# A change to a kernel

A Trainium2 kernel in raw Bass. Each change is traced through the code before it is run; then its result is given, and at the end why.

## The inputs

From the reference program:

~~~python
D_MODEL = 1024
BATCH = 1
SEQ = 256
DEPTH = 1
GRID_W = 64
CTX_LEN = 256
EPS = 1e-6
DN_HEADS = 4
DN_DK = 128
DN_DV = 128
DN_KEY = DN_HEADS * DN_DK
DN_VAL = DN_HEADS * DN_DV
DN_CONV = 3
CHUNK = 64
SC_WIDTH = 512
SC_CONV = 3
FN_GROUPS = 4
FN_GROUP_DIM = 128
FN_WIDTH = FN_GROUPS * FN_GROUP_DIM
N_BRANCH = 3
D_FF = ((8 * D_MODEL // 3 + 255) // 256) * 256
IN_SIZES = (2 * DN_KEY + DN_VAL, DN_VAL, 4 * DN_HEADS, 3 * SC_WIDTH, FN_WIDTH)
N_IN = 2 * DN_KEY + DN_VAL + DN_VAL + 4 * DN_HEADS + 3 * SC_WIDTH + FN_WIDTH
DEPTH_2 = 2
HEAD_DIM = 64
ROPE_BASE = 10000.0
CHUNK_2 = 128
D_RET = D_MODEL // 2
D_MLSTM = D_MODEL // 2
H_RET = D_RET // HEAD_DIM
H_MLSTM = D_MLSTM // HEAD_DIM
CONV_W = 3
AB_IN = 4 * D_RET + 4 * D_MLSTM + 4 * H_MLSTM
AB_SPLITS = tuple(int(s) for s in np.cumsum([D_RET] * 4 + [D_MLSTM] * 4))
H_ATTN = D_MODEL // HEAD_DIM
H_KV = 4
GQA_G = H_ATTN // H_KV
WINDOW = 128
BLK = 128
ATTN_IN = D_MODEL + 2 * H_KV * HEAD_DIM
def setup_inputs(seed=0):
    out = dict(first_inputs(seed))
    for name, value in second_inputs(seed + 1).items():
        if name != "x":
            out[name + "_2"] = value
    return out
def setup_inputs(seed=0):
    import zlib
    import numpy as np
    out = dict(_drawn_inputs(seed))
    spreads = {}
    factors = {'ctx': 12.032,
     'c_ctx': 20.693,
     'norm1_g': 6.198,
     'dn_a_log': 2.978,
     'dn_onorm_g': 35.307,
     'b_gate': 8.0,
     'norm2_g': 8.0,
     'final_g': 2.683,
     'norm_w_2': 5.555,
     'ret_norm_w_2': 8.0,
     'mlstm_conv_b_2': 64.0,
     'mlstm_norm_w_2': 46.26,
     'attn_q_norm_w_2': 21.458,
     'attn_k_norm_w_2': 8.0,
     'attn_sink_2': 8.0}
    for name, (base, spread) in spreads.items():
        noise = np.random.default_rng([zlib.crc32(name.encode()), seed]).standard_normal(out[name].shape)
        drawn = base * np.exp(spread * noise) if base else spread * noise
        out[name] = jnp.asarray(drawn.astype(out[name].dtype))
    for name, factor in factors.items():
        out[name] = (out[name] * factor).astype(out[name].dtype)
    return out
~~~

## The kernel

This version passes the check below. Parts that the changes do not touch are left out, as marked.

~~~python
import numpy as np
import concourse.bass as bass
import concourse.mybir as mybir
F32 = mybir.dt.float32
F32R = mybir.dt.float32r
ALU = mybir.AluOpType
ACT = mybir.ActivationFunctionType
AX = mybir.AxisListType
P = 128
D = 1024
KD = D // P
L = 256
T = 2 * L
CH = 128
NC = T // CH
# ... lines 16 to 22 left out
GROUPS = ((0, 8), (8, 8), (16, 6))
MODS = 3 * 24
MODS_FIRST = 9
# ... lines 26 to 31 stand in the diff
                  ("sconv", 12), ("onorm", 1), ("alog", 1), ("dtb", 1), ("eps", 1), ("eps64", 1), ("lgp", 8), ("lgb", 16),
                  ("mconv", 24), ("mcb", 8), ("gateb", 1), ("gatef", 1), ("retn", 4), ("mn", 4), ("qnw", 1), ("knw", 1),
                  ("sink", 16), ("poscol", 2), ("pick", 2), ("unused", 1)):
# ... lines 35 to 43 left out
CALL, NCALL = _columns((("ident", P), ("mean_d", P), ("ones", P), ("mean_128", P), ("mean_64", P), ("big_f", P),
                        ("big_b", P)))
C1, NC1 = _columns((("lev_f", (LV - 1) * 64), ("lev_b", (LV - 1) * 64), ("id64", 64), ("dft_ch", 2 * P), ("dft_tok", 4 * L)))
# ... lines 47 to 53 stand in the diff
ALL_POOL = ("z", "scc", "sx", "sb", "fn", "mg", "mv", "mo")
def make_plan():
    tile, chunks, entries, entry_of, fences = {}, [], [], {}, []
    def add(*key):
        tile[key] = len(tile)
# ... lines 59 to 97 left out
    def mod(count=1):
        for _ in range(count):
            n = mods[0]
            if n < MODS:
                chunk("mod", n)
                direct([("modrow", n)])
            if 0 < n <= MODS:
                add("modcol", n - 1)
            mods[0] += 1
# ... lines 107 to 154 left out
    for b, (gate, y) in enumerate((("g1", "ysc"), ("g2", "yfn"))):
# ... lines 156 to 158 left out
            split("w_gate", 4 * b + j, [(gate, 2 * j), (gate, 2 * j + 1)])
        for j in range(2):
# ... lines 161 to 198 stand in the diff
    add("oss", 1)
    use([("g0", 5)])
    add("osp", 0)
    add("osp", 1)
    split("w_gate", 11, [("g0", 6), ("g0", 7)])
# ... lines 204 to 264 left out
    def front(s):
        two = (2 * s, 2 * s + 1)
# ... lines 267 to 350 left out
def build(nc, dram, out):
# ... lines 352 to 355 left out
    def sb(name, shape, at=None, dt=F32):
        n = int(np.prod(shape[1:]))
        start = words[0] if at is None else at
        assert start + n <= limit, (name, start + n, limit)
        if at is None:
            words[0] += n
        return nc.alloc_sbuf_tensor_at(name, list(shape), dt, offset=base + 4 * start)
# ... lines 363 to 368 left out
    phase_at = words[0]
# ... lines 370 to 376 left out
    tiny = sb("tiny", [P, 320])
# ... lines 378 to 389 left out
    arena = words[0]
    def S(name):
        a, b = SMALL[name]
        return small[:, a:b]
# ... lines 394 to 403 left out
    qk = sb("qk", [P, 8, T], arena)
# ... lines 405 to 408 left out
    a2 = arena + 12288
# ... lines 410 to 415 left out
    fch = sb("fch", [P, 2, 4, 2, P], a2)
    fy = sb("fy", [P, 4, L], a2 + 6696)
    sgate = sb("sgate", [P, KD, L], a2 + 2600)
    rows = sb("rows", [P, 4, T], arena + 8192)
    sqr = sb("sqr", [P, 2, T], arena + 10240)
# ... lines 421 to 435 stand in the diff
    ogate = sqh[:, :, 0:L]
    zsave = sb("zsave", [P, 4, L], h_at - 4096)
# ... lines 438 to 520 left out
    def sem(name):
        if name not in named:
            named[name] = nc.alloc_semaphore(name)
        return named[name]
    def full(eng, *key):
        eng.wait_ge(psum_full, tile[key] + 1)
    def evacuated(eng, *key):
        eng.wait_ge(bank_free[tile[key] % BANKS], tile[key] // BANKS + 1)
    def bank(*key):
        return ps[:, tile[key] % BANKS, :]
    def free(ins, *key):
        ins.then_inc(bank_free[tile[key] % BANKS], 1)
# ... lines 533 to 555 left out
    def chunk_of(s):
        return (s, (1, 0, 3, 2)[s])
    def vbf(i):
        return B["vb"][:, i].rearrange("p a b -> p (a b)")
    def softplus_act(act, link, name, r, midway=None):
        act.wait_ge(sem(name + "_x"), 1)
        link(nc.scalar.activation(r[:, 1, :], r[:, 0, :], ACT.Abs))
        nc.scalar.activation(r[:, 1, :], r[:, 1, :], ACT.Exp, scale=-1.0).then_inc(sem(name + "_e"), 1)
# ... lines 564 to 568 left out
        V = nc.vector
# ... lines 570 to 579 left out
    def scan_dve(dve, src, dst, op, start, done):
        V = nc.vector
        for d in range(2):
            rr = slice(32 * d, 32 * d + 32)
            turn = 1 if d == 0 else -1
            for c in range(NC):
                tk = slice(CH * c, CH * c + CH)
# ... lines 587 to 605 left out
    def _(sp):
# ... lines 607 to 610 left out
        for n, ch in enumerate(chunks):
# ... lines 612 to 617 left out
            src = dram[ch["name"]][ch["i"]]
            sp.dma_start(raw[n % RAW][:, 0:src.shape[1]], src).then_inc(landed[n % RAW], 16)
# ... lines 620 to 632 left out
    def _(pool):
        link = linker(pool, "pool", pool_own)
        def lo(e):
            if entries[e]["by"]:
                pool.wait_ge(hi_ready, e + 1)
                nc.gpsimd.tensor_tensor(wl[e % SPLIT][:, 0:entries[e]["words"]], part(e),
                                        wh[e % SPLIT][:, 0:entries[e]["words"]].bitcast(F32),
                                        ALU.subtract).then_inc(lo_ready[1], 1)
# ... lines 641 to 716 left out
    def _(pe):
# ... lines 718 to 720 left out
        def begin(*key):
            t = tile[key]
            assert t == nexts[0], (key, t, nexts[0])
            nexts[0] += 1
            if t >= BANKS:
                pe.wait_ge(bank_free[t % BANKS], t // BANKS)
            return ps[:, t % BANKS, :]
        def close(ins):
            ins.then_inc(psum_full, 1)
# ... lines 730 to 737 left out
        def dense(key, xh, xl, nk, cols, before=None):
# ... lines 739 to 749 left out
        def by_token(what, half):
# ... lines 751 to 754 left out
            for c in range(NC):
                b = begin(what, half, c)
                tk = slice(CH * c, CH * c + CH)
# ... lines 758 to 797 left out
        def mod(count=1):
            for _ in range(count):
                mod_one()
        def square_sum(name, k, src=sqh):
# ... lines 802 to 823 left out
        def group_sums(key, w, src, groups=range(4)):
# ... lines 825 to 835 left out
        def group_spread(key, src, heads=1):
            b = begin(*key)
            for g in range(4):
                rows = (slice(0, P),) if heads == 1 else HALF
                for e, h in enumerate(rows):
                    r = 32 * g + 16 * e
                    ins = nc.tensor.matmul(b[h, P * g:P * g + P], ident[:, r:r + 1].to_broadcast([P, h.stop - h.start]),
                                           src, start=True, stop=True)
# ... lines 844 to 852 left out
        def behind(name, m, src=sqh):
# ... lines 854 to 875 left out
        def ffn(nm, norm_name, halves, early=None, after=None):
            cols = slice(T - L * halves, T)
            xh, xl = lambda k: h_hi[:, k, cols], lambda k: h_lo[:, k, cols]
            for g, (k0, nk) in enumerate(GROUPS):
# ... lines 880 to 893 left out
                for m in range(KD):
                    dense(("fo" + nm, KD * g + m), lambda k: gh[:, k, cols], lambda k: gl[:, k, cols], nk, cols,
                          (lambda k: pe.wait_ge(sem("g_split" + nm), k0 + k + 1)) if m == 0 else None)
# ... lines 897 to 934 left out
                ins = nc.tensor.matmul(b[:, 256 * t:256 * t + 256], fnT[:, g, P * t:P * t + P], K1("dft_ch"),
                                       start=True, stop=True)
# ... lines 937 to 958 left out
        for br, (gate, y, src) in enumerate((("g1", "ysc", scy), ("g2", "yfn", fy))):
# ... lines 960 to 962 left out
            for m in range(KD):
                if m % 4 == 0:
# ... lines 965 to 978 stand in the diff
                for i in hh:
                    r = 32 * d + i
# ... lines 981 to 993 stand in the diff
                    for hf, h in enumerate(HALF):
# ... lines 995 to 1001 stand in the diff
                    if lv == 1:
                        evacuated(pe, "X0T", n)
                    else:
                        evacuated(pe, "ZT", n, lv - 1)
                    b = begin("Y", n, lv)
# ... lines 1007 to 1011 left out
                for n in two:
# ... lines 1013 to 1023 left out
                    b = begin("Z", n, lv)
                    for i in hh:
                        for h in HALF:
# ... lines 1027 to 1032 stand in the diff
                        b = begin("KQ", n)
                        for i in hh:
                            ins = nc.tensor.matmul(b[:, P * i:P * i + P], qk[:, i, tk], qk[:, 4 + i, tk],
                                                   start=True, stop=True)
                        close(ins)
            for n in two:
                evacuated(pe, "ZT", n, LV - 2)
            bs = [begin("Y", n, LV - 1) for n in two]
            for i in hh:
                for d, b in enumerate(bs):
                    near, far = HALF[d], HALF[1 - d]
                    ins = nc.tensor.matmul(b[near, 64 * i:64 * i + 64], B["A"][far, d, i, near],
# ... lines 1045 to 1050 stand in the diff
            bs = [begin("ZT", n, LV - 1) for n in two]
            for i in hh:
                for d, b in enumerate(bs):
                    near = HALF[d]
                    ins = nc.tensor.matmul(b[near, 64 * i:64 * i + 64], Tmc[near, d, i, :], Yc[near, d, i, :],
                                           start=True, stop=True)
# ... lines 1057 to 1102 stand in the diff
            group_sums(("oss", i), CA("mean_128")[:, 0:32], vbf(i))
        for m in range(5, KD):
            hdense(("g0", m), LAT)
# ... lines 1106 to 1128 left out
        for what, src, x in (("rswq", "rq", lq), ("rswk", "rk", lk)):
# ... lines 1130 to 1146 left out
        def scores(what, key, c):
            b = [begin(what, key, e) for e in range(2)]
            tk = slice(CH * c, CH * c + CH)
# ... lines 1150 to 1222 left out
        def rows_of(s):
            cc = chunk_of(s)
            lines = [slice(32 * d, 32 * d + 32) for d in range(2)]
            tk = [slice(CH * c, CH * c + CH) for c in cc]
# ... lines 1227 to 1388 left out
    def _(act):
        link = linker(act, "act", act_own)
        A = nc.scalar.activation
        eps = S("eps")
        modn = [0]
        def hi(e):
# ... lines 1395 to 1399 left out
            A(wh[e % SPLIT][:, 0:x["words"]], part(e), ACT.Copy).then_inc(hi_ready, 1)
        ahead = splitter(hi)
        def mod(count=1):
            for _ in range(count):
                n = modn[0]
                modn[0] += 1
                if n < MODS:
                    full(act, "modrow", n)
                    free(A(modrow[:, n % 2, :], bank("modrow", n)[:, 0:256], ACT.Copy), "modrow", n)
        def square(name, k, nm_res, dst=sqh):
# ... lines 1410 to 1420 left out
        def behind(name, m, of, nm_res, dst=sqh):
# ... lines 1422 to 1425 left out
        def shift(name, nidx, nm_res):
            lay, sec = nidx // 2, 3 * (nidx % 2)
            for k in range(KD):
                act.wait_ge(sem(name + "_mul"), k + 1)
                for r, cc in nm_res:
                    v = 0 if r is res_l else 1
                    ins = A(h_hi[:, k, cc], hraw[:, k % 4, cc], ACT.Identity,
                            bias=mods[:, lay, 8 * sec + k, v:v + 1])
                ins.then_inc(sem(name + "_hi"), 1)
        def decay(d, n):
            if d + n == 0:
                act.wait_ge(sem("ctx2_in"), 32)
            if n < 8:
                A((Wd if d == 0 else Wb)[:, 4 * (n % 2) + n // 2, :], K2("dist_f" if d == 0 else "dist_b"), ACT.Exp,
                  scale=S("lgb")[:, 8 * d + n:8 * d + n + 1])
            else:
                A(QD[:, d, n - 8, :], K2("pos_f" if d == 0 else "pos_b"), ACT.Exp,
                  scale=S("lgp")[:, 2 * (n - 8) + d:2 * (n - 8) + d + 1])
        CT, LT = (res_c, slice(0, L)), (res_l, slice(L, T))
        def final_squares(k):
            A(sqh[:, k, L:T], res_l[:, k, :], ACT.Square)
            A(sqh[:, k, 0:L], res_l[:, k, :], ACT.Square, scale=S("fing")[:, k:k + 1]).then_inc(sem("b1_sq"), 1)
        def ffn(nm, halves, early=None, after=None):
            c0 = T - L * halves
            for g, (k0, nk) in enumerate(GROUPS):
# ... lines 1451 to 1454 left out
                for j in range(k0, k0 + nk + 1):
# ... lines 1456 to 1458 left out
                    if j < k0 + nk:
                        ahead("fa" + nm, j)
                        full(act, "fa" + nm, j)
                        if j >= 4:
                            act.wait_ge(sem("g_split" + nm), j - 3)
# ... lines 1464 to 1466 left out
                    if j > k0:
                        i = j - 1
                        evacuated(act, "fb" + nm, i)
                        A(gh[:, i - k0, c0:T], sil[:, i % 4, c0:T], ACT.Copy).then_inc(sem("g_hi" + nm), 1)
# ... lines 1471 to 1483 left out
        A(S("cvec"), S("cvec"), ACT.Silu).then_inc(sem("cst_ready"), 1)
# ... lines 1485 to 1491 left out
        for m in range(13):
            if m < 12:
# ... lines 1494 to 1500 left out
                lat = bank("qkv", m)[:, 0:L] if only else bank("qkv", m)[:, L:T]
                free(A(cb[:, m % 3, L + 2:L + 2 + 4 * (GRID + 1)].rearrange("p (r w) -> p r w", r=4)[:, :, 0:GRID],
                       lat.rearrange("p (r w) -> p r w", r=4), ACT.Copy), "qkv", m)
            if m >= 1:
                i = m - 1
                dst = qk[:, i, :] if i < 8 else vT[:, i - 8, :]
# ... lines 1507 to 1516 left out
        A(rows[0:64, 0, :], bank("ba", 0)[0:64, :], ACT.Identity, bias=S("dtb")[0:64, :]).then_inc(sem("dsp_x"), 1)
# ... lines 1518 to 1522 left out
        for what in ("z", "scc", "sx", "sb", "fn"):
            for i in range(4):
                if i % 2 and what != "z":
# ... lines 1526 to 1531 left out
                    A(sqr[:, m % 2, cc], qk[:, m, cc], ACT.Square).then_inc(sem("l2_sq"), 1)
# ... lines 1533 to 1554 left out
        A(tiny[:, 64:96].rearrange("p (c x) -> p c x", c=NC)[:, :, 4:8], GT[:, :, 32:36],
          ACT.Exp).then_inc(sem("eG"), 1)
# ... lines 1557 to 1571 left out
        for gate, off, dst in (("g1", 8, gate0), ("g2", 16, sgate)):
            for m in range(8):
                ahead(gate, m)
# ... lines 1575 to 1601 stand in the diff
                    h = HALF[d] if lv == LV - 1 else slice(0, P)
                    full(act, "Y", n, lv)
                    free(A(Yc[h, d], bank("Y", n, lv)[h, 0:256].rearrange("p (h e) -> p h e", h=4), ACT.Copy),
                         "Y", n, lv)
                if lv == 2 and s % 2 == 0:
                    ahead("g0", s, depth=2)
                if lat and lv == 1:
# ... lines 1609 to 1632 stand in the diff
            A(B["vb"][:, i].rearrange("p (h a) b -> p h (a b)", h=2), oacc[:, 2 * i:2 * i + 2, :],
              ACT.Square).then_inc(sem("o_sq"), 1)
# ... lines 1635 to 1640 stand in the diff
        ahead("wo", 0, depth=2)
        mod(2)
        for k in range(KD):
            evacuated(act, "ydn", k)
            A(mgh[:, k, :], merged[:, k, :], ACT.Copy).then_inc(sem("mg_hi"), 1)
# ... lines 1646 to 1655 left out
        A(rc[:, 64:P], bank("ss", "b1")[:, 64:P], ACT.Sqrt, bias=eps).then_inc(sem("fin_eps"), 1)
# ... lines 1657 to 1660 left out
        A(rfin[:], bank("sp", "b1")[:, L:T], ACT.Copy).then_inc(sem("fin_copied"), 1)
        mod(2)
        shift("b1", 2, (CT, LT))
        for what, dst, sc in (("rq", lq, 1.0), ("rk", lk, 0.125)):
# ... lines 1665 to 1670 left out
        A(tin2[:, 0:16], tin2[:, 16:32], ACT.Exp).then_inc(sem("decays"), 1)
# ... lines 1672 to 1707 left out
        def conv_silu(m):
            dst = lq[:, m, :] if m < 4 else lk[:, m - 4, :]
            act.wait_ge(sem("mconv_sum"), m + 1)
            A(dst.rearrange("p (r w) -> p r w", r=2),
              cy2[:, m % 2, 0:2 * (L + 1)].rearrange("p (r w) -> p r w", r=2)[:, :, 0:L], ACT.Silu,
              bias=S("mcb")[:, m:m + 1]).then_inc(sem("mconv_done"), 1)
# ... lines 1714 to 1733 left out
        A(scr[0:64, 0, :], scr[0:64, 1, :], ACT.Identity, bias=S("gatef")[0:64, :]).then_inc(sem("mlf_x"), 1)
# ... lines 1735 to 1746 left out
        def front(s):
            for d in range(2 if s > 0 else 0):
                n = 2 * s + d
                end = CH - 1 if d == 0 else 0
# ... lines 1751 to 1756 left out
            for d in range(2):
# ... lines 1758 to 1762 left out
                A(tin3[:, 8 * d:8 * d + 8], tin3[:, 16 + 8 * d:24 + 8 * d], ACT.Exp).then_inc(sem("mW"), 1)
        front(0)
        act.wait_ge(sem("NS_zero"), 1)
        for s in range(NC):
# ... lines 1767 to 1779 left out
            for d, c in enumerate(chunk_of(s)):
                n = 2 * s + d
                full(act, "MN", n)
                dst = mout[:, :, CH * c:CH * c + CH] if d == 0 else mback[c][:]
# ... lines 1784 to 1794 left out
        for k in range(KD):
            if k >= 4:
                act.wait_ge(sem("mout_ready"), k - 3)
            A(rmh[:, k, :], (rout if k < 4 else mout)[:, k % 4, :], ACT.Copy).then_inc(sem("rm_hi"), 1)
# ... lines 1799 to 1836 left out
        for u in range(16 + 2):
            if u == 1:
                mod(3)
            if u < 16:
# ... lines 1841 to 1846 left out
                A(t4[:, 6:8], t4[:, 8:10], ACT.Exp).then_inc(sem("e_ready"), 1)
# ... lines 1848 to 1854 left out
            if u >= 2:
                w_ = u - 2
                evacuated(act, "ao", w_)
                A(aoh[:, w_ // 2, P * (w_ % 2):P * (w_ % 2) + P], otmp[:, w_ % 2, :],
                  ACT.Copy).then_inc(sem("ao_hi"), 1)
# ... lines 1860 to 1867 left out
    def _(dve):
        link = linker(dve, "dve", dve_own)
        V = nc.vector
        modn = [0]
        def lo(e):
            if entries[e]["by"] == 0:
                dve.wait_ge(hi_ready, e + 1)
                V.tensor_tensor(wl[e % SPLIT][:, 0:entries[e]["words"]], part(e),
                                wh[e % SPLIT][:, 0:entries[e]["words"]].bitcast(F32),
                                ALU.subtract).then_inc(lo_ready[0], 1)
        ahead = splitter(lo)
        def mod(count=1):
            for _ in range(count):
                n = modn[0]
                modn[0] += 1
                if 0 < n <= MODS:
                    n -= 1
                    full(dve, "modcol", n)
                    lay, c = n // 24, n % 24
                    o = 48 * lay + 2 * c
                    bias = S("bmod")[:, o:o + 2].unsqueeze(2).to_broadcast([P, 2, 2])
                    parts = bank("modcol", n)[:, 0:256].rearrange("p (m j r) -> p m r j", m=2, j=4)[:, :, 0:2, :]
                    link(V.tensor_reduce(mods[:, lay, 2 * c:2 * c + 2, :], parts, AX.X, ALU.add))
                    free(V.tensor_tensor(mods[:, lay, 2 * c:2 * c + 2, :], mods[:, lay, 2 * c:2 * c + 2, :], bias,
                                         ALU.add), "modcol", n)
                    if c in (7, 19):
                        evacuated(dve, "modcol", n)
                        i = 2 * lay + (c == 19)
                        sec = 1 if c == 7 else 4
                        g = S("gain")[:, 8 * i:8 * i + 8].unsqueeze(2).to_broadcast([P, KD, 2])
                        link(V.scalar_tensor_tensor(coef[:, i], mods[:, lay, 8 * sec:8 * sec + 8, :], 1.0, g,
                                                    ALU.add, ALU.mult))
# ... lines 1900 to 1933 left out
        def ffn(nm, lay, halves, early=None):
            c0 = T - L * len(halves)
            for g, (k0, nk) in enumerate(GROUPS):
# ... lines 1937 to 1939 left out
                for j in range(k0, k0 + nk + 1):
# ... lines 1941 to 1950 left out
                    if j > k0:
                        i = j - 1
                        dve.wait_ge(sem("g_hi" + nm), i + 1)
                        V.tensor_tensor(gl[:, i - k0, c0:T], sil[:, i % 4, c0:T],
                                        gh[:, i - k0, c0:T].bitcast(F32), ALU.subtract).then_inc(sem("g_split" + nm), 1)
# ... lines 1956 to 1976 left out
        for m in range(12):
# ... lines 1978 to 1982 left out
            conv(cy[:, m % 2, at:], cb[:, m % 3, at:], S("dconv")[:, 3 * m:3 * m + 3], n).then_inc(sem("conv_sum"), 1)
# ... lines 1984 to 2033 left out
            free(V.tensor_tensor(scy[:, i, :], bank("sb", i)[:, 0:L], scy[:, i, :], ALU.mult), "sb", i)
# ... lines 2035 to 2054 left out
        for m in range(KD):
            evacuated(dve, "g2", m)
            full(dve, "yfn", m)
            link(V.tensor_tensor(sgate[:, m, :], bank("yfn", m)[:, 0:L], sgate[:, m, :], ALU.mult))
            free(V.tensor_tensor(merged[:, m, :], merged[:, m, :], sgate[:, m, :], ALU.add), "yfn", m)
        full(dve, "yfn", 7)
# ... lines 2061 to 2071 stand in the diff
                big = CA("big_f" if d == 0 else "big_b")
                evacuated(dve, "GR", n)
                V.tensor_tensor(tiny[:, 168 + 4 * d:172 + 4 * d], GRb[:, d, :, end],
# ... lines 2075 to 2081 stand in the diff
                dve.wait_ge(sem("D"), n + 1)
                full(dve, "KK", n)
# ... lines 2084 to 2090 stand in the diff
                    mask = K1("lev_f" if d == 0 else "lev_b")[h, 0:64].unsqueeze(1).to_broadcast([64, 4, 64])
                    ins = V.tensor_tensor(Xc[h, d, 0], B["A"][h, d, :, h], mask, ALU.mult)
                ins.then_inc(sem("x0_ready"), 1)
                for h in HALF:
                    ins = V.tensor_copy(Ac[h, d], B["A"][h, d, :, h])
                ins.then_inc(sem("blocks"), 1)
# ... lines 2097 to 2115 stand in the diff
                n, c = 2 * s + d, cs[d]
                if lat and (lv, d) == (1, 0):
                    late_decay(1)
                if lat and lv == 2:
# ... lines 2120 to 2126 stand in the diff
                if lv == 4:
                    dve.wait_ge(sem("D"), n + 1)
                    kds = tiny[:, 176 + 4 * d:180 + 4 * d].unsqueeze(2).to_broadcast([P, 4, P])
                    ins = V.tensor_tensor(B["kd"][:, d], ktok[:, c], kds, ALU.mult)
                    if not lat:
# ... lines 2132 to 2138 stand in the diff
            for lv in range(1, LV):
                if lv == 3 and s % 2 == 0:
                    ahead("g0", s, depth=2)
                for d in range(2):
# ... lines 2143 to 2149 left out
                            ins = V.tensor_tensor(B["TT"][h, d, :, h], TTc[h, d], zt[h], ALU.subtract)
                    else:
                        near, far = HALF[d], HALF[1 - d]
                        ins = V.tensor_scalar(B["TT"][near, d, :, far], zt[near], -1.0, None, ALU.mult)
                    free(ins, "ZT", n, lv)
                    if lv < LV - 1:
                        full(dve, "Z", n, lv)
                        free(V.tensor_tensor(Tmc[:, d], Tmc[:, d],
# ... lines 2158 to 2189 stand in the diff
            V.reciprocal(B["kd"][:, i, 0, :], B["kd"][:, i, 0, :]).then_inc(sem("o_inv"), 1)
        for i in range(2):
            full(dve, "osp", i)
            o = oacc[:, 2 * i:2 * i + 2, :]
            free(V.scalar_tensor_tensor(o, o, S("onorm"), bank("osp", i).rearrange("p (h t) -> p h t", h=2),
# ... lines 2195 to 2197 left out
            ahead("g0", 6 + i, depth=1)
        ahead("wo", 0, depth=2)
# ... lines 2200 to 2206 stand in the diff
            V.tensor_tensor(mgl[:, m, :], merged[:, m, :], mgh[:, m, :].bitcast(F32),
                            ALU.subtract).then_inc(sem("mg_split"), 1)
# ... lines 2209 to 2267 left out
        for s in range(NC):
# ... lines 2269 to 2272 left out
            for what, d in jobs:
                c = cc[d]
                full(dve, what, s)
                dst = rout[:, :, CH * c:CH * c + CH]
                src = bank(what, s).rearrange("p (t e) -> p t e", t=4)
# ... lines 2278 to 2342 left out
        for s in range(NC):
            for d, c in enumerate(chunk_of(s)):
                rr = slice(32 * d, 32 * d + 32)
                tk = slice(CH * c, CH * c + CH)
                end = CH * c + (CH - 1 if d == 0 else 0)
# ... lines 2348 to 2372 left out
        def weights(s):
            for g in range(2):
                for d, c in enumerate(chunk_of(s)):
                    n = 2 * s + d
                    end = CH - 1 if d == 0 else 0
                    big = CA("big_b" if d == 0 else "big_f")
# ... lines 2379 to 2444 left out
        for k in range(KD):
# ... lines 2446 to 2448 left out
            V.tensor_tensor(rml[:, k, :], (rout if k < 4 else mout)[:, k % 4, :], rmh[:, k, :].bitcast(F32),
                            ALU.subtract).then_inc(sem("rm_split"), 1)
        def project(what, lay, halves):
            for m in range(KD):
                ahead(what, m, depth=min(SPLIT, KD + 2 - m))
                full(dve, what, m)
                for r, cc in halves:
                    v = 0 if r is res_l else 1
                    src = bank(what, m)[:, cc] if len(halves) == 2 else bank(what, m)[:, 0:L]
# ... lines 2458 to 2569 left out
    for lv in range(LV - 1):
# ... lines 2571 to 2696 left out
    for nm, w1, w2 in (("0", a["w_ffn_in"][0], a["w_ffn_out"][0]), ("1", a["ffn_w_in_2"][0], a["ffn_w_out_2"][0]),
                       ("2", a["ffn_w_in_2"][1], a["ffn_w_out_2"][1])):
# ... lines 2699 to 2702 left out
def kernel(**inputs):
# ... lines 2704 to 2707 left out
    for name, a in layout({k: np.asarray(v) for k, v in inputs.items()}).items():
        a = np.ascontiguousarray(a)
        arrays["in_" + name] = a
        dram[name] = nc.dram_tensor("in_" + name, a.shape, mybir.dt.from_np(a.dtype), kind="ExternalInput").ap()
# ... lines 2712 to 2716 left out
~~~

## The check

Each version is built for the chip and then run in the instruction-level simulator with its race detector on. The run must end, and the outputs must be finite and agree with the reference within bounds. A version can fail by a data race, a semaphore race, a deadlock, NaN or inf, wrong values, a read of memory that it has not written, or a refusal by the build. The simulator fills memory that was never written with NaN and refuses most reads of bytes that still belong to an earlier tile.

## Change 1, to the kernel above

~~~diff
--- before.py
+++ after.py
@@ -26,6 +26,7 @@
 EPS = 1e-6
 BIG = 1e30
 LV = 7
+MOD_LEVELS = (1, 3, 5)
 SMALL = {}
 _n = 0
 for _name, _w in (("cvec", 32), ("bmod", 144), ("gain", 48), ("fing", 8), ("bgate", 24), ("dconv", 36),
@@ -47,7 +48,7 @@
 C2, NC2 = _columns((("rope_c", L), ("rope_s", L), ("swap", P), ("dist_f", P), ("dist_b", P),
                     ("keep_f", P), ("keep_b", P), ("pos_f", P), ("pos_b", P), ("pair", 4 * P), ("pairx", 4 * P), ("hot", 40)))
 def sprinkled(nm, j):
-    return {"1": (2, 4, 8, 10, 14, 18, 20), "2": (2,)}.get(nm, ()).count(j)
+    return {"1": (4, 10, 18), "2": (2,)}.get(nm, ()).count(j)
 RETENTION_NORM = ((), (("rss", 0),), (("rss", 1), ("rsp", 0), ("rss", 2)), (("rsp", 1), ("rss", 3), ("rsp", 2)))
 MLSTM_NORM = ((("mss", 0), ("mss", 1), ("msp", 0)),
               (("mss", 2), ("msp", 1), ("mss", 3), ("msp", 2), ("msp", 3)))
@@ -161,38 +162,49 @@
             chunk("w_scfn", 2 * b + j)
             direct([(y, 4 * j + i) for i in range(4)])
     fence()
-    for s in range(NC):
-        two = (2 * s, 2 * s + 1)
+    for s in range(NC + 1):
+        two, past = (2 * s, 2 * s + 1), (2 * s - 2, 2 * s - 1)
+        if s < NC:
+            for n in two:
+                add("GR", n)
+            for n in two:
+                add("KK", n)
+        if s == 0:
+            mod(4)
+        else:
+            for n in past:
+                add("W", n)
+            for n in past:
+                add("V", n)
+            for n in past:
+                if s > 2:
+                    add("O", n)
+        if s == NC:
+            continue
         for n in two:
-            add("GR", n)
-            add("KK", n)
-        for n in two:
-            mod(2 - n % 2)
             add("X0T", n)
-        mod()
+        for n in past:
+            if s > 0:
+                add("U", n)
         if s % 2 == 0:
             load("w_gate", 8 + s // 2, [("g0", s), ("g0", s + 1)])
-        for lv in range(1, LV):
+        for lv in range(1, LV - 1):
             for n in two:
                 add("Y", n, lv)
             for n in two:
                 add("ZT", n, lv)
-                if lv < LV - 1:
-                    add("Z", n, lv)
+                add("Z", n, lv)
+            if lv in MOD_LEVELS:
+                mod()
             for n in two:
                 if s >= 2 and lv == 1:
                     add("KQ", n)
+        for n in two:
+            add("Y", n, LV - 1)
+        mod()
+        for n in two:
+            add("ZT", n, LV - 1)
         use([("g0", s)])
-        for n in two:
-            add("W", n)
-        for n in two:
-            add("V", n)
-        for n in two:
-            if s >= 2:
-                add("O", n)
-        for n in two:
-            if s < 3:
-                add("U", n)
     split("w_gate", 10, [("g0", 4)])
     entry(KD * P, [("g0", 5)])
     add("oss", 0)
@@ -421,15 +433,16 @@
     l2c = sb("l2c", [P, 2, P], arena + 11264)
     DB = ("A", "Tm", "TT", "X", "Y", "vb", "kd")
     B = {name: sb("d_" + name, [P, 2, 4, CH], a2 + 1024 * i) for i, name in enumerate(DB)}
-    B["E"] = sb("d_E", [P, 2, 4, CH], arena + 8192)
+    E2 = (sb("d_E", [P, 2, 4, CH], arena + 8192), qk[:, 4:8, 0:L].rearrange("p i (d c) -> p d i c", d=2))
     B["aT"] = sb("d_aT", [P, 2, 4, CH], spare)
-    B["wT"] = B["A"]
-    Xc = sb("d_Xc", [P, 2, 2, 4, 64], a2 + 1024 * DB.index("X"))
+    B["wT"] = B["X"]
+    B["new"] = B["vb"]
+    Xc = sb("d_Xc", [P, 2, 2, 4, 64], phase_at + C1["dft_ch"][0])
     Tmc = sb("d_Tmc", [P, 2, 4, 64], a2 + 1024 * DB.index("Tm"))
     TTc = sb("d_TTc", [P, 2, 4, 64], a2 + 1024 * DB.index("Tm") + 512)
     Yc = sb("d_Yc", [P, 2, 4, 64], a2 + 1024 * DB.index("Y"))
     Ac = sb("d_Ac", [P, 2, 4, 64], a2 + 1024 * DB.index("Y") + 512)
-    B["qg"] = B["E"]
+    eGl = lambda s, d: tiny[:, (160, 184)[s % 2] + 4 * d:(164, 188)[s % 2] + 4 * d]
     oacc = sb("oacc", [P, 4, L], a2 + 7168)
     GRb = sb("GRb", [P, 2, 4, CH], arena + 9216)
     St = sb("St", [P, 2, 4, P], a2 + 8192)
@@ -965,14 +978,11 @@
                     w = slot("w_scfn", 2 * br + m // 4)
                 o = P * (m % 4)
                 plain((y, m), lambda k: w[:, 512 * k + o:512 * k + o + P], lambda k: src[:, k, :], 4, L)
-        for s in range(NC):
-            two = (2 * s, 2 * s + 1)
-            lat = s >= 2
+        hh = range(4)
+        def before_blocks(s):
             cs = chunk_of(s)
-            hh = range(4)
-            for n in two:
-                d, c = n % 2, cs[n % 2]
-                tk = slice(CH * c, CH * c + CH)
+            for d in range(2):
+                n, tk = 2 * s + d, slice(CH * cs[d], CH * cs[d] + CH)
                 if n == 0:
                     evacuated(pe, "gt", 0)
                 b = begin("GR", n)
@@ -981,13 +991,64 @@
                     ins = nc.tensor.matmul(b[:, P * i:P * i + P], ident[:, r:r + 1].to_broadcast([P, P]), RM[:, tk],
                                            start=True, stop=True)
                 close(ins)
+            for d in range(2):
+                n, tk = 2 * s + d, slice(CH * cs[d], CH * cs[d] + CH)
                 b = begin("KK", n)
                 for i in hh:
                     ins = nc.tensor.matmul(b[:, P * i:P * i + P], qk[:, i, tk], qk[:, i, tk],
                                            start=True, stop=True)
                 close(ins)
+        def new_values(s):
+            for n in (2 * s, 2 * s + 1):
+                pe.wait_ge(sem("kbg_ready"), n + 1)
+                evacuated(pe, "ZT", n, LV - 1)
+                b = begin("W", n)
+                for i in hh:
+                    ins = nc.tensor.matmul(b[:, P * i:P * i + P], B["X"][:, n % 2, i, :], B["TT"][:, n % 2, i, :],
+                                           start=True, stop=True)
+                close(ins)
+            for n in (2 * s, 2 * s + 1):
+                evacuated(pe, "W", n)
+                pe.wait_ge(sem("ops_ready"), n + 1)
+                if s == 0:
+                    pe.wait_ge(sem("S_zero"), 1)
+                else:
+                    evacuated(pe, "U", n - 2)
+                b = begin("V", n)
+                for i in hh:
+                    nc.tensor.matmul(b[:, P * i:P * i + P], B["TT"][:, n % 2, i, :], B["vb"][:, n % 2, i, :],
+                                     start=True, stop=False)
+                    ins = nc.tensor.matmul(b[:, P * i:P * i + P], B["wT"][:, n % 2, i, :], St[:, n % 2, i, :],
+                                           start=False, stop=True)
+                close(ins)
+            if s >= 2:
+                for n in (2 * s, 2 * s + 1):
+                    evacuated(pe, "V", n)
+                    b = begin("O", n)
+                    for i in hh:
+                        nc.tensor.matmul(b[:, P * i:P * i + P], St[:, n % 2, i, :], E2[s % 2][:, n % 2, i, :],
+                                         start=True, stop=False)
+                        ins = nc.tensor.matmul(b[:, P * i:P * i + P], B["new"][:, n % 2, i, :], B["aT"][:, n % 2, i, :],
+                                               start=False, stop=True)
+                    close(ins)
+        def state_products(s):
+            for n in (2 * s, 2 * s + 1):
+                evacuated(pe, "V", n)
+                b = begin("U", n)
+                for i in hh:
+                    ins = nc.tensor.matmul(b[:, P * i:P * i + P], B["kd"][:, n % 2, i, :], B["new"][:, n % 2, i, :],
+                                           start=True, stop=True)
+                close(ins)
+        for s in range(NC):
+            two = (2 * s, 2 * s + 1)
+            lat = s >= 2
+            cs = chunk_of(s)
+            before_blocks(s)
+            if s == 0:
+                mod(4)
+            else:
+                new_values(s - 1)
             for n in two:
-                mod(2 - n % 2)
                 pe.wait_ge(sem("x0_ready"), n + 1)
                 b = begin("X0T", n)
                 for i in hh:
@@ -995,7 +1056,8 @@
                         ins = nc.tensor.matmul(b[h, 64 * i:64 * i + 64], Xc[h, n % 2, 0, i, :],
                                                ident[h, 64 * hf:64 * hf + 64], start=True, stop=True)
                 close(ins)
-            mod()
+            if s > 0:
+                state_products(s - 1)
             for lv in range(1, LV - 1):
                 for n in two:
                     pe.wait_ge(sem("x_level"), 10 * s + 2 * (lv - 1) + n % 2 + 1)
@@ -1027,6 +1089,8 @@
                             ins = nc.tensor.matmul(b[h, 64 * i:64 * i + 64], Yc[h, n % 2, i, :],
                                                    Tmc[h, n % 2, i, :], start=True, stop=True)
                     close(ins)
+                if lv in MOD_LEVELS:
+                    mod()
                 for n in two:
                     if lat and lv == 1:
                         tk = slice(CH * cs[n % 2], CH * cs[n % 2] + CH)
@@ -1045,6 +1109,7 @@
                                            B["TT"][far, d, i, far], start=True, stop=True)
                     if i == 3:
                         close(ins)
+            mod()
             for n in two:
                 evacuated(pe, "Y", n, LV - 1)
                 evacuated(pe, "Z", n, LV - 2)
@@ -1057,46 +1122,7 @@
                     if i == 3:
                         close(ins)
             hdense(("g0", s), LAT)
-            for n in two:
-                pe.wait_ge(sem("kbg_ready"), n + 1)
-                evacuated(pe, "ZT", n, LV - 1)
-                b = begin("W", n)
-                for i in hh:
-                    ins = nc.tensor.matmul(b[:, P * i:P * i + P], B["X"][:, n % 2, i, :], B["TT"][:, n % 2, i, :],
-                                           start=True, stop=True)
-                close(ins)
-            for n in two:
-                evacuated(pe, "W", n)
-                pe.wait_ge(sem("ops_ready"), n + 1)
-                if s == 0:
-                    pe.wait_ge(sem("S_zero"), 1)
-                else:
-                    evacuated(pe, "U", n - 2)
-                b = begin("V", n)
-                for i in hh:
-                    nc.tensor.matmul(b[:, P * i:P * i + P], B["TT"][:, n % 2, i, :], B["vb"][:, n % 2, i, :],
-                                     start=True, stop=False)
-                    ins = nc.tensor.matmul(b[:, P * i:P * i + P], B["wT"][:, n % 2, i, :], St[:, n % 2, i, :],
-                                           start=False, stop=True)
-                close(ins)
-            if lat:
-                for n in two:
-                    evacuated(pe, "V", n)
-                    b = begin("O", n)
-                    for i in hh:
-                        nc.tensor.matmul(b[:, P * i:P * i + P], St[:, n % 2, i, :], B["qg"][:, n % 2, i, :],
-                                         start=True, stop=False)
-                        ins = nc.tensor.matmul(b[:, P * i:P * i + P], B["Y"][:, n % 2, i, :], B["aT"][:, n % 2, i, :],
-                                               start=False, stop=True)
-                    close(ins)
-            if s < 3:
-                for n in two:
-                    evacuated(pe, "V", n)
-                    b = begin("U", n)
-                    for i in hh:
-                        ins = nc.tensor.matmul(b[:, P * i:P * i + P], B["kd"][:, n % 2, i, :], B["Y"][:, n % 2, i, :],
-                                               start=True, stop=True)
-                    close(ins)
+        new_values(NC - 1)
         hdense(("g0", 4), LAT)
         for i in range(2):
             pe.wait_ge(sem("o_sq"), i + 1)
@@ -1575,27 +1601,41 @@
                 full(act, gate, m)
                 free(A(dst[:, m, :], bank(gate, m)[:, 0:L], ACT.Sigmoid, bias=S("bgate")[:, off + m:off + m + 1]),
                      gate, m)
-        def open_gate(m):
+        def open_gate(m, how=ACT.Sigmoid):
             full(act, "g0", m)
-            free(A(ogate[:, m, :], bank("g0", m)[:, 0:L], ACT.Sigmoid, bias=S("bgate")[:, m:m + 1]), "g0", m)
+            free(A(ogate[:, m, :], bank("g0", m)[:, 0:L], how, bias=S("bgate")[:, m:m + 1]), "g0", m)
+        def decay_exp(s, d):
+            n = 2 * s + d
+            act.wait_ge(sem("E1"), n + 1)
+            A(tiny[:, 176 + 4 * d:180 + 4 * d], tiny[:, 168 + 4 * d:172 + 4 * d], ACT.Exp)
+            A(E2[s % 2][:, d], E2[s % 2][:, d], ACT.Exp, scale=-1.0).then_inc(sem("D"), 1)
+        def weights_out(n):
+            full(act, "W", n)
+            free(A(B["wT"][:, n % 2], bank("W", n).rearrange("p (h e) -> p h e", h=4), ACT.Copy, scale=-1.0), "W", n)
+        def values_out(n):
+            full(act, "V", n)
+            free(A(B["new"][:, n % 2], bank("V", n).rearrange("p (h e) -> p h e", h=4), ACT.Copy), "V", n)
+        evacuated(act, "yfn", 7)
         for s in range(NC):
-            cs = chunk_of(s)
             lat = s >= 2
             for d in range(2):
                 n = 2 * s + d
                 end = CH - 1 if d == 0 else 0
-                if s == 0:
-                    evacuated(act, "yfn", 7)
-                else:
-                    evacuated(act, "U", 2 * s - 1)
                 full(act, "GR", n)
                 free(A(GRb[:, d], bank("GR", n).rearrange("p (h e) -> p h e", h=4), ACT.Copy), "GR", n)
                 evacuated(act, "GR", n)
-                A(tiny[:, 160 + 4 * d:164 + 4 * d], GRb[:, d, :, end], ACT.Exp).then_inc(sem("eGl"), 1)
-                act.wait_ge(sem("E1"), n + 1)
-                A(tiny[:, 176 + 4 * d:180 + 4 * d], tiny[:, 168 + 4 * d:172 + 4 * d], ACT.Exp)
-                A(B["E"][:, d], B["E"][:, d], ACT.Exp, scale=-1.0).then_inc(sem("D"), 1)
-            mod(4)
+                if s >= 2:
+                    evacuated(act, "U", n - 4)
+                A(eGl(s, d), GRb[:, d, :, end], ACT.Exp).then_inc(sem("eGl"), 1)
+            for d in range(2):
+                decay_exp(s, d)
+                if s > 0:
+                    weights_out(2 * s - 2 + d)
+            if s == 0:
+                mod(4)
+            else:
+                for d in range(2):
+                    values_out(2 * s - 2 + d)
             for lv in range(1, LV):
                 for d in range(2):
                     n = 2 * s + d
@@ -1609,24 +1649,21 @@
                     for d in range(2):
                         n = 2 * s + d
                         act.wait_ge(sem("E2"), n - 3)
-                        A(B["E"][:, d], B["E"][:, d], ACT.Exp, scale=-1.0).then_inc(sem("DT"), 1)
+                        A(E2[s % 2][:, d], E2[s % 2][:, d], ACT.Exp, scale=-1.0).then_inc(sem("DT"), 1)
                 if lat and lv == 2:
                     for d in range(2):
                         n = 2 * s + d
                         evacuated(act, "KQ", n)
-                        A(B["E"][:, d], GRb[:, d], ACT.Exp).then_inc(sem("eGR"), 1)
-            for d in range(2):
-                n = 2 * s + d
-                full(act, "W", n)
-                free(A(B["wT"][:, d], bank("W", n).rearrange("p (h e) -> p h e", h=4), ACT.Copy, scale=-1.0),
-                     "W", n)
-            open_gate(s)
+                        A(E2[s % 2][:, d], GRb[:, d], ACT.Exp).then_inc(sem("eGR"), 1)
+                if lv in MOD_LEVELS or lv == LV - 1:
+                    mod()
+            open_gate(s, ACT.Identity)
             if s == 3:
                 ahead("g0", 4)
-            for d in range(2):
-                n = 2 * s + d
-                full(act, "V", n)
-                free(A(B["Y"][:, d], bank("V", n).rearrange("p (h e) -> p h e", h=4), ACT.Copy), "V", n)
+        for n in (6, 7):
+            weights_out(n)
+        for n in (6, 7):
+            values_out(n)
         for i in range(2):
             if i == 0:
                 evacuated(act, "O", 7)
@@ -1635,6 +1672,7 @@
         for i in range(2):
             full(act, "oss", i)
             free(A(B["kd"][:, i, 0, :], bank("oss", i)[:, 0:P], ACT.Sqrt, bias=eps), "oss", i)
+        A(ogate[:, 0:4, :], ogate[:, 0:4, :], ACT.Sigmoid)
         for m in range(4, KD):
             ahead("g0", m)
             open_gate(m)
@@ -2061,11 +2099,32 @@
         V.memset(B["TT"][:], 0.0)
         V.memset(St[:], 0.0).then_inc(sem("S_zero"), 1)
         dve.wait_ge(sem("S_zero"), 1)
+        def outputs_and_state(s):
+            if s >= 2:
+                for d in range(2):
+                    n, c = 2 * s + d, chunk_of(s)[d] - 2
+                    full(dve, "O", n)
+                    dst = oacc[:, :, CH * c:CH * c + CH]
+                    src = bank("O", n).rearrange("p (h e) -> p h e", h=4)
+                    if s == 2:
+                        free(V.tensor_copy(dst, src), "O", n)
+                    else:
+                        if d == 0:
+                            evacuated(dve, "O", 5)
+                        free(V.tensor_tensor(dst, dst, src, ALU.add), "O", n)
+            if s < 3:
+                for d in range(2):
+                    n = 2 * s + d
+                    dve.wait_ge(sem("eGl"), n + 1)
+                    full(dve, "U", n)
+                    for i in range(4):
+                        ins = V.scalar_tensor_tensor(St[:, d, i], St[:, d, i], eGl(s, d)[:, i:i + 1],
+                                                     bank("U", n)[:, P * i:P * i + P], ALU.mult, ALU.add)
+                    free(ins, "U", n)
         for s in range(NC):
             cs = chunk_of(s)
             lat = s >= 2
-            if s > 0:
-                full(dve, "U", 2 * s - 1)
+            E = E2[s % 2]
             for d in range(2):
                 n, c = 2 * s + d, cs[d]
                 end = CH - 1 if d == 0 else 0
@@ -2075,7 +2134,7 @@
                                 GT[:, c, 32 * d:32 * d + 4], ALU.subtract)
                 for i in range(4):
                     g = GT[:, c, 32 * d + i:32 * d + i + 1]
-                    ins = V.scalar_tensor_tensor(B["E"][:, d, i], GRb[:, d, i], g, big, ALU.subtract, ALU.max)
+                    ins = V.scalar_tensor_tensor(E[:, d, i], GRb[:, d, i], g, big, ALU.subtract, ALU.max)
                 ins.then_inc(sem("E1"), 1)
             for d in range(2):
                 n, c = 2 * s + d, cs[d]
@@ -2084,7 +2143,7 @@
                 for i in range(4):
                     be = GT[:, c, 64 + 4 * d + i:65 + 4 * d + i]
                     ins = V.scalar_tensor_tensor(B["A"][:, d, i], bank("KK", n)[:, P * i:P * i + P], be,
-                                                 B["E"][:, d, i], ALU.mult, ALU.mult)
+                                                 E[:, d, i], ALU.mult, ALU.mult)
                 free(ins, "KK", n)
                 evacuated(dve, "KK", n)
                 for h in HALF:
@@ -2097,19 +2156,22 @@
                 dve.wait_ge(sem("x0_ready"), n + 1)
                 idb = K1("id64").unsqueeze(1).to_broadcast([P, 4, 64])
                 V.tensor_tensor(Tmc[:, d], idb, Xc[:, d, 0], ALU.subtract).then_inc(sem("t_init"), 1)
+            if s == 0:
+                mod(4)
             for d in range(2):
                 n = 2 * s + d
                 full(dve, "X0T", n)
                 idb = K1("id64").unsqueeze(1).to_broadcast([P, 4, 64])
                 free(V.tensor_tensor(TTc[:, d], idb, bank("X0T", n)[:, 0:256].rearrange("p (h e) -> p h e", h=4),
                                      ALU.subtract), "X0T", n)
-            mod(4)
+            if s > 0:
+                outputs_and_state(s - 1)
             def late_decay(d):
                 n, c = 2 * s + d, cs[d]
                 big = CA("big_b" if d == 0 else "big_f")
                 for i in range(4):
                     g = GT[:, c, 32 * d + i:32 * d + i + 1]
-                    ins = V.scalar_tensor_tensor(B["E"][:, d, i], GRb[:, d, i], g, big, ALU.subtract, ALU.max,
+                    ins = V.scalar_tensor_tensor(E[:, d, i], GRb[:, d, i], g, big, ALU.subtract, ALU.max,
                                                  reverse0=True)
                 ins.then_inc(sem("E2"), 1)
             def beside(lv, d):
@@ -2120,7 +2182,7 @@
                     dve.wait_ge(sem("DT"), n - 3)
                     full(dve, "KQ", n)
                     free(V.tensor_tensor(B["aT"][:, d], bank("KQ", n).rearrange("p (h e) -> p h e", h=4),
-                                         B["E"][:, d], ALU.mult), "KQ", n)
+                                         E[:, d], ALU.mult), "KQ", n)
                 if lv == 3:
                     bet = GT[:, c, 64 + 4 * d:68 + 4 * d].unsqueeze(2).to_broadcast([P, 4, P])
                     V.tensor_tensor(B["vb"][:, d], vtok[:, c], bet, ALU.mult)
@@ -2132,7 +2194,7 @@
                         ins.then_inc(sem("ops_ready"), 1)
                 if lat and lv == 5:
                     dve.wait_ge(sem("eGR"), n - 3)
-                    V.tensor_tensor(B["qg"][:, d], qk[:, 4:8, CH * c:CH * c + CH], B["E"][:, d],
+                    V.tensor_tensor(E[:, d], qk[:, 4:8, CH * c:CH * c + CH], E[:, d],
                                     ALU.mult).then_inc(sem("ops_ready"), 1)
             if lat:
                 late_decay(0)
@@ -2158,32 +2220,14 @@
                                              bank("Z", n, lv)[:, 0:256].rearrange("p (h e) -> p h e", h=4),
                                              ALU.subtract), "Z", n, lv)
                     beside(lv, d)
+                if lv in MOD_LEVELS or lv == LV - 1:
+                    mod()
             for d in range(2):
                 n, c = 2 * s + d, cs[d]
                 full(dve, "Y", n, LV - 1)
                 bx = tiny[:, 96 + 8 * c + 4 * d:100 + 8 * c + 4 * d].unsqueeze(2).to_broadcast([P, 4, P])
                 V.tensor_tensor(B["X"][:, d], ktok[:, c], bx, ALU.mult).then_inc(sem("kbg_ready"), 1)
-            if lat:
-                for d in range(2):
-                    n, c = 2 * s + d, cs[d] - 2
-                    full(dve, "O", n)
-                    dst = oacc[:, :, CH * c:CH * c + CH]
-                    src = bank("O", n).rearrange("p (h e) -> p h e", h=4)
-                    if s == 2:
-                        free(V.tensor_copy(dst, src), "O", n)
-                    else:
-                        if d == 0:
-                            evacuated(dve, "O", 5)
-                        free(V.tensor_tensor(dst, dst, src, ALU.add), "O", n)
-            if s < 3:
-                for d in range(2):
-                    n = 2 * s + d
-                    dve.wait_ge(sem("eGl"), n + 1)
-                    full(dve, "U", n)
-                    for i in range(4):
-                        ins = V.scalar_tensor_tensor(St[:, d, i], St[:, d, i], tiny[:, 160 + 4 * d + i:161 + 4 * d + i],
-                                                     bank("U", n)[:, P * i:P * i + P], ALU.mult, ALU.add)
-                    free(ins, "U", n)
+        outputs_and_state(NC - 1)
         ahead("g0", 5)
         for i in range(2):
             evacuated(dve, "oss", i)
@@ -2200,7 +2244,7 @@
         mod(2)
         for m in range(KD):
             full(dve, "ydn", m)
-            evacuated(dve, "g0", m)
+            evacuated(dve, "g0", max(m, 4))
             link(V.tensor_tensor(ogate[:, m, :], bank("ydn", m)[:, 0:L], ogate[:, m, :], ALU.mult))
             free(V.tensor_tensor(merged[:, m, :], merged[:, m, :], ogate[:, m, :], ALU.add), "ydn", m)
             dve.wait_ge(sem("mg_hi"), m + 1)
~~~

### Trace

1. The diff, in order.
- `MOD_LEVELS = (1, 3, 5)` is new; `sprinkled("1")` drops from seven entries to three.
- `make_plan`: W, V, O of step s move into step s+1, U after X0T; GR, GR, KK, KK; mods are redistributed.
- Buffers: `E2` has two halves, the second over `qk[:, 4:8, 0:L]`; `wT` moves to `X`, `new` to `vb`, `Xc` to the `dft_ch` columns, `eGl` gets tiny 160/184.
- PE: `before_blocks`, `new_values`, `state_products`, and mods inside the levels.
- ACT: gate with `Identity` and a later `Sigmoid`; `decay_exp`, `weights_out`, `values_out`; the `U` wait before GR goes.
- DVE: `outputs_and_state`, `E`, mods, `max(m, 4)`; `full(dve, "U", 2 * s - 1)` goes.

2. Does PE begin tiles in plan order, as `assert t == nexts[0]` demands?
- s=0: GR0, GR1, KK0, KK1, mod(4), X0T0, X0T1, then levels. PE does the same.
- s=1: GR2, GR3, KK2, KK3, W0, W1, V0, V1, X0T2, X0T3, U0, U1. `new_values(0)`, the X0T loop and `state_products(0)` match.
- s=3: past=(4,5), `s > 2` adds O4, O5; `new_values(2)` emits O because 2 >= 2.
- s=4: W6, W7, V6, V7, O6, O7, then `continue`; `new_values(NC - 1)` matches.
- Within a level the mod stands after Z and before KQ on both sides; at level 6 between Y and ZT on both. Order agrees.

3. Are the mod counts equal? Old scan: 2+1+1 per step, 16 in all. New: 4 at s=0 plus 3+1 per step, 20. Three fixed lists agree (PE, ACT, DVE each 4 then 4 per step), and the sprinkles lose 4. The total stays the same.

4. Can the shifted order deadlock? Relative to GR at s=3, with the eight PSUM banks that the Trainium skill gives: Y(-7), Y(-6), modrow(-5), modcol(-4), ZT(-3), ZT(-2), g0(-1), GR 0-1, KK 2-3, W 4-5, V 6-7, O 8-9, X0T 10-11, U 12-13.
- W0 needs modcol, freed by DVE before it issues `kbg_ready`. V1 needs g0, freed by ACT at the end of the old step. O needs GR, freed at once by ACT.
- X0T1 needs KK1, which needs D for d=1; ACT reaches it after `weights_out(4)`, which needs only W0, and W0 does not need KK1 freed. No cycle.
- U needs W evacuated; Y at level 1 needs V evacuated, which ACT does before its levels. ZT at level 1 needs O evacuated, which DVE does in `outputs_and_state` before its levels.
- s=0: DVE reaches `mod(4)` after both D; ACT has issued both D before its own `mod(4)`. It runs through.

5. Is `X` safe as `wT`? `weights_out(n)` waits `full(act, "W", n)`, so the W product has read `X[:, d]`; V waits `evacuated(pe, "W", n)`. The next write of X is `kbg_ready` behind `full(dve, "Y", n, LV - 1)`, later on PE than V. Matmuls complete in program order by the Trainium skill's TensorE page, so one `psum_full` count covers V. `Xc` no longer shares X, as the overlap would require.

6. Is `vb` safe as `new`? V reads `vb` before `full(act, "V", n)` releases the overwrite. O and U wait `evacuated(pe, "V", n)`. The refill at level 3 of the next step is behind `full(dve, "U", n)`. After s=3 ACT squares into `vb` behind `evacuated(act, "O", 7)`. Closed.

7. Does removing the ACT and DVE `U` waits expose something?
- GRb: ACT overwrites it at the next step. DVE's readers finished before E1 and, for latent steps, E2, both of which ACT has waited on. ACT's own eGR reads come before its frees of Y at level 6, for which PE waits (`evacuated(pe, "Y", n, LV - 1)`) before it begins the next GR, and ACT waits `full(act, "GR", n)` before the overwrite.
- A: rewritten behind `full(dve, "KK", n)`, after Y at level 6 on PE.
- kd and aT: rewritten at levels 4 and 2, after `outputs_and_state` saw U and O.
- TT: diagonal rewritten at level 5, behind a ZT later than V.
- tiny 168 and 176: DVE waited D and ACT waits E1.
- St: updated after `full U`, PE reading O earlier; V waits `evacuated(pe, "U", n - 2)`.

8. `eGl`: step 0 writes 160-167, step 1 184-191, step 2 160 again after `evacuated(act, "U", n - 4)`. Kds end at 184, so no printed name is hit. Other uses of 184-191 would stand in left-out lines.

9. `E2[1]`: does something still need q columns 0:256? `KQ` and the qg product read q only for s >= 2, chunks 2 and 3, columns 256-511. The rearranged shape is [P, 2, 4, 128], as `d_E`. At s=1 and s=3 DVE writes E first, ACT exponentiates in place, then A is formed. At s=2 qg sits in `E2[0]` until O4, O5, while s=3 uses `E2[1]`. Nothing overlaps.

10. `Xc` needs 1024 words; `dft_ch` 256 plus `dft_tok` 1024 give 1280, so `lev` and `id64` survive. First write follows `full(dve, "KK", 0)`, after every DFT product on PE. The later C2 load, awaited as `ctx2_in`, must now also follow PE's level-5 reads of Xc; its wait on the SP queue is left out, so no fault is shown.

11. Gates: `Identity` keeps the bias, and a plain `Sigmoid` follows on `ogate[:, 0:4, :]`. Is that same-engine read ordered? g0 3 is freed after its write; the tile eight later is `oss` 0 (W, W, V, V, O, O, g0 4, oss 0), and ACT waits `full(act, "oss", i)` before the sigmoid. DVE waits g0 4, issued by ACT after the sigmoid, so m=0..3 read finished gates.

12. Weighing: counts, bank order and each moved buffer close in printed lines. The riskiest new access is `Xc` over the DFT tables, closed at the front by `full(dve, "KK", n)`, its far end resting on a left-out wait. The forecast is a pass.

Verdict before the run: it passes the check (chance of passing: 77 in 100).

### Result

The version passed the check. It also gave the right result on a Trainium2 chip.

## Why change 1 passed

A near version deadlocked:

~~~text
DeadlockException: Deadlock detected!
simulate(): machine quiescent with 55 timeline(s) still parked — deadlock:
  core 0 I-15659: parked on SemWait { wait: SyncWait { sync_type: semaphore, id: 105, ant_name: Some("bank_free4"), wait_mode: sem_ge_imm, wait_value: Some(33), wait_reg: None }, receive_overhead_ns: 8 }
  core 0 I-18414: parked on SemWait { wait: SyncWait { sync_type: semaphore, id: 100, ant_name: Some("psum_full"), wait_mode: sem_ge_imm, wait_value: Some(269), wait_reg: None }, receive_overhead_ns: 7 }
[cut]
~~~

From that version to this one:

~~~diff
--- before.py
+++ after.py
@@ -195,9 +195,9 @@
                 add("ZT", n, lv)
                 add("Z", n, lv)
+            if lv in MOD_LEVELS:
+                mod()
             for n in two:
                 if s >= 2 and lv == 1:
                     add("KQ", n)
-            if lv in MOD_LEVELS:
-                mod()
         for n in two:
             add("Y", n, LV - 1)
@@ -1090,4 +1090,6 @@
                                                    Tmc[h, n % 2, i, :], start=True, stop=True)
                     close(ins)
+                if lv in MOD_LEVELS:
+                    mod()
                 for n in two:
                     if lat and lv == 1:
@@ -1098,6 +1100,4 @@
                                                    start=True, stop=True)
                         close(ins)
-                if lv in MOD_LEVELS:
-                    mod()
             for n in two:
                 evacuated(pe, "ZT", n, LV - 2)
~~~

The tightest place is PSUM bank reuse at level 1 of the latent steps. `begin` makes PE wait for the tile eight earlier to be freed.

Number the tiles from Y: Y 0-1, ZT/Z 2-5, mod (modrow, modcol) 6-7, KQ 8-9. Level 2 is then Y 10-11, ZT/Z 12-15. The last Z of level 2 (15) reuses modcol's bank (7), which DVE frees at the end of level 1. KQ's banks come round only at level 3's Y, 16-17, after `beside(2, d)` has freed them.

The near version put KQ at 6-7 and mod at 8-9. The last Z of level 2 then reused the second KQ's bank. DVE frees that KQ in `beside(lv, d)`, called after `full(dve, "Z", n, lv)` for that same Z, so PE and DVE wait on each other.

The message fits. `bank_free4` at 33 is a wait for tile 260 to be freed, as `begin` of tile 8·33+4 = 268 makes it (ACT's `evacuated(act, "KQ", n)` for a KQ at tile 260 would wait for the same count); `psum_full` at 269 is a wait for tile 268 to be full. It names neither tiles nor engines, so PE and DVE at the first latent step, s=2, are likely.

What decides is `if lv in MOD_LEVELS: mod()` standing before the KQ loop, in plan and in PE; the rule is from the code. The old scan had no mod inside the levels.

The trace in hindsight. The forecast was right. Step 4 was the deciding check, but it stopped at ZT of level 1 of s=3. It never placed modrow, modcol and KQ against level 2, where the near version locks; its printed distances recount correctly.

Step 12 is false in "bank order and each moved buffer close in printed lines": bank order was traced only to ZT of level 1, and step 10 itself left the end of `Xc` to an unprinted wait. Its riskiest access, `Xc`, is not where the near version broke.

Steps 8 and 10 leaned on left-out lines. The passing run shows no clash over tiny 184-191 or the `Xc` region in the simulator. Steps 3, 9 and 11 recount correctly.

To carry over. When tiles are inserted into a rotation of eight PSUM banks, follow each late-freed tile to the tile eight places on, through the next level too, and check that its consumer frees it without first waiting for that later tile.
